# A change to a kernel

A Trainium2 kernel in raw Bass. Each change is traced through the code before it is run; then its result is given, and at the end why.

## The inputs

From the reference program:

~~~python
D_MODEL = 1024
BATCH = 1
SEQ = 1024
DEPTH = 1
DEC_BATCH = 1
DEC_SEQ = 32
PAST_LEN = 2048
CHUNK = 64
N_META = 16
D_LRU = 512
LRU_BLOCKS = 8
LRU_BLOCK = D_LRU // LRU_BLOCKS
CONV_W = 4
LRU_C = 8.0
MLSTM_HEADS = 4
MLSTM_HEAD_DIM = 128
D_MLSTM = MLSTM_HEADS * MLSTM_HEAD_DIM
D_MIX = D_LRU + D_MLSTM
D_IN = 2 * D_LRU + 4 * D_MLSTM + 2 * MLSTM_HEADS
PEER_HEADS = 8
PEER_KEYS = 128
PEER_EXPERTS = PEER_KEYS * PEER_KEYS
PEER_QDIM = 256
PEER_HALF = PEER_QDIM // 2
PEER_TOPK = 16
PEER_BLOCK = 128
EPS = 1e-6
kernel_name = 'hymba_rglru_mlstm_peer_stream_step'
~~~

The reference program's inputs, by name, type and shape:

~~~text
x_prompt: float32 [1, 1024, 1024]
x_sample: float32 [1, 32, 1024]
state_conv: float32 [1, 1, 3, 512]
state_lru: float32 [1, 1, 512]
state_mlstm_c: float32 [1, 1, 4, 128, 128]
state_mlstm_n: float32 [1, 1, 4, 128]
state_mlstm_m: float32 [1, 1, 4]
meta_tokens: float32 [16, 1024]
w_in: float32 [1, 1024, 3080]
b_gates: float32 [1, 8]
conv_w: float32 [1, 4, 512]
conv_b: float32 [1, 512]
lru_wa: float32 [1, 8, 64, 64]
lru_ba: float32 [1, 512]
lru_wx: float32 [1, 8, 64, 64]
lru_bx: float32 [1, 512]
lru_lambda: float32 [1, 512]
mlstm_norm: float32 [1, 512]
w_out: float32 [1, 1024, 1024]
norm_mix: float32 [1, 1024]
norm_ffn: float32 [1, 1024]
peer_wq: float32 [1, 1024, 2048]
peer_keys1: float32 [1, 128, 128]
peer_keys2: float32 [1, 128, 128]
peer_u: float32 [1, 16384, 1024]
peer_v: float32 [1, 16384, 1024]
norm_final: float32 [1024]
~~~

## The kernel

This version passes the check below. Parts that the changes do not touch are left out, as marked.

~~~python
import numpy as np
import concourse.bass as bass
from concourse import mybir
from contextlib import ExitStack
D_MODEL = 1024
SEQ = 1024
SAMPLE = 32
META = 16
D_LRU = 512
HEADS = 4
HEAD = 128
CONV_W = 4
D_IN = 2 * D_LRU + 4 * HEADS * HEAD + 2 * HEADS
PEER_HEADS = 8
TOPK = 16
P = 128
CM = D_MODEL // P
FT = D_LRU // P
BLOCKS = SEQ // P
EPS = 1e-6
GELU_CUBIC = 0.044715
# ... lines 22 to 35 stand in the diff
OUT_PARTS = WIDE_PARTS + tuple(7 + t for t in WIDE_PARTS)
T_XL, T_GATES, T_GL, T_Q, T_K, T_V, T_O = 37, 43, 45, 52, 59, 66, 73
# ... lines 38 to 40 left out
T_LRU = 55
T_CHUNK = 74
# ... lines 43 to 48 stand in the diff
MIXER_LEAD = 3
def spread(ap, axis, n):
    shape = list(ap.shape)
    shape[axis] = n
    return ap.to_broadcast(shape)
def is_count(v, number):
    return isinstance(v, int) and v == number
def program(nc, x_prompt, x_sample, meta, w_in, vecs, conv_w, b_gates, lru_wa, lru_wx, w_out, ffn_row, final_row,
            wq, keys, peer_u, peer_v, conv0, lru0, c0, m0, y_prompt, y_sample, conv_out, lru_out, c_out, m_out):
    fp32, u32 = mybir.dt.float32, mybir.dt.uint32
    ALU, ACT, AX = mybir.AluOpType, mybir.ActivationFunctionType, mybir.AxisListType
    ctx = ExitStack()
    with ctx:
        def sb(name, shape, dt=fp32):
            return ctx.enter_context(nc.sbuf_tensor(name, shape, dt))
        def sem(name):
            return ctx.enter_context(nc.semaphore(name))
        win = sb("win", [P, CM, D_IN])
        wout = sb("wout", [P, CM, D_MODEL])
# ... lines 68 to 74 stand in the diff
        bg = sb("bg", [HEADS, 2])
        ident = sb("ident", [P, P])
        mask = sb("mask", [P, P])
        rep = sb("rep", [P, SAMPLE])
# ... lines 79 to 85 left out
        ring = sb("ring", [P, RING, D_MODEL])
        xcur = sb("xcur", [P, D_MODEL])
        idx = sb("idx", [P, PEER_HEADS * TOPK], u32)
# ... lines 89 to 97 stand in the diff
        xl = sb("xl", [P, FT, CONV_W - 1 + P])
        G = sb("G", [P, FT, P])
# ... lines 100 to 111 left out
        stat = sb("stat", [P, 9])
        hstat = sb("hstat", [P, HEADS])
        tops = sb("tops", [P, 2, TOPK])
        topi = sb("topi", [P, 2, TOPK], u32)
        ci = sb("ci", [P, 3, TOPK], u32)
# ... lines 117 to 123 stand in the diff
        t1 = xn[:, 0:512].rearrange("p (f t) -> p f t", f=FT)
        t2 = xn[:, 512:1024].rearrange("p (f t) -> p f t", f=FT)
# ... lines 126 to 142 left out
        acc = ctx.enter_context(nc.psum_tensor("acc", [P, D_MODEL], fp32))
        bank = [ctx.enter_context(nc.psum_tensor(f"bank{b}", [P, 512], fp32)) for b in range(6)]
        bA, bB, bC, bD, bE, bF = bank
        def by4(b):
            return b[:, :].rearrange("p (f t) -> p f t", f=FT)
# ... lines 148 to 150 left out
        s_rows_bc = sem("s_rows_bc")
# ... lines 152 to 157 left out
        s_row = [sem(f"s_row{r}") for r in range(RING)]
        s_y_out = sem("s_y_out")
        s_state_out = sem("s_state_out")
        s_zero = sem("s_zero")
        s_blocks = sem("s_blocks")
        s_const = sem("s_const")
        s_pool = sem("s_pool")
        s_setup = sem("s_setup")
        s_setup_e, s_setup_l, s_setup_a = sem("s_setup_e"), sem("s_setup_l"), sem("s_setup_a")
# ... lines 167 to 173 stand in the diff
        s_gl_ps, s_gl, s_gl_arg, s_gl_exp = sem("s_gl_ps"), sem("s_gl"), sem("s_gl_arg"), sem("s_gl_exp")
        s_ri_ps, s_ri_exp, s_r, s_a, s_m2, s_mult, s_lru = (sem(f"s_{n}") for n in ("ri_ps", "ri_exp", "r", "a", "m2", "mult", "lru"))
        s_q_ps, s_q, s_k_ps, s_k, s_v_ps, s_v = (sem(f"s_{n}") for n in ("q_ps", "q", "k_ps", "k", "v_ps", "v"))
        s_g_ps, s_fneg, s_fabs, s_fln, s_mrow, s_rows = (sem(f"s_{n}") for n in ("g_ps", "fneg", "fabs", "fln", "mrow", "rows"))
        s_dg, s_cols_ps, s_cols, s_bc_ps, s_qd, s_wmask, s_w = (sem(f"s_{n}") for n in ("dg", "cols_ps", "cols", "bc_ps", "qd", "wmask", "w"))
        s_kt_ps, s_kw, s_s_ps, s_p, s_num_ps, s_num, s_c_ps, s_c = (sem(f"s_{n}") for n in ("kt_ps", "kw", "s_ps", "p", "num_ps", "num", "c_ps", "c"))
        s_o_ps, s_o, s_hsq, s_hrs, s_ym, s_ym_ps, s_ymT = (sem(f"s_{n}") for n in ("o_ps", "o", "hsq", "hrs", "ym", "ym_ps", "ymT"))
        s_out_ps, s_h2, s_rstd2, s_xn2, s_x2_ps, s_x2 = (sem(f"s_{n}") for n in ("out_ps", "h2", "rstd2", "xn2", "x2_ps", "x2"))
        s_qp_ps, s_q2, s_score, s_topk, s_gmax, s_gate, s_sel = (sem(f"s_{n}") for n in ("qp_ps", "q2", "score", "topk", "gmax", "gate", "sel"))
        s_qs_tile, s_qrow, s_qs_ps, s_q2s, s_score_s = (sem(f"s_{n}") for n in ("qs_tile", "qrow", "qs_ps", "q2s", "score_s"))
        s_rows_ps, s_rowbuf = sem("s_rows_ps"), sem("s_rowbuf")
        s_pool_turn, s_dve_turn, s_sp_turn = sem("s_pool_turn"), sem("s_dve_turn"), sem("s_sp_turn")
        s_dve, s_act = sem("s_dve"), sem("s_act")
        def streams_before(b):
            return 0 if b is None else b + 1
        def experts_before(b):
            return 0 if b is None else b * P + SAMPLE
        def heads_before(b):
            return 0 if b is None else b * PEER_HEADS + SAMPLE // TOPK
        def n_experts(b):
# ... lines 194 to 211 stand in the diff
        def projected(v):
            return 1 if is_count(v, 0) or is_count(v, 1) else v
# ... lines 214 to 220 stand in the diff
            w_cols = w_in.rearrange("(c p) n -> p c n", p=P)
            def load_win(g):
                lo, hi = 512 * g, min(512 * g + 512, D_IN)
                sp.dma_start(win[:, :, lo:hi], w_cols[:, :, lo:hi]).then_inc(s_win[g], 16)
            def held():
                sp.sem_inc(s_sp_turn, 1)
            def load_wq(b, tiles):
                for ft in tiles:
                    if ft < 2:
                        sp.wait_ge(s_ym_ps, streams_before(b) + 1)
                    else:
                        sp.wait_ge(s_qp_ps, b * 16 + ft - 1)
                    held()
                    sp.dma_start(wq_buf[ft % 2][:, :, :], wq[ft]).then_inc(s_wq[ft % 2], 16)
# ... lines 235 to 241 left out
            def store_y(b, dst):
                sp.wait_ge(s_y, streams_before(b) + 1)
                held()
                sp.dma_start(dst, xn[0:n_experts(b), :]).then_inc(s_y_out, 16)
# ... lines 246 to 252 stand in the diff
            sp.dma_start(xn[SAMPLE:BOTH, :], meta).then_inc(s_x, 16)
            sp.dma_start(vec[:, :], vecs).then_inc(s_small, 16)
# ... lines 255 to 263 left out
            for half in range(2):
                lo = half * 64
                sp.dma_start(wa[lo:lo + 64, :, lo:lo + 64], lru_wa[half]).then_inc(s_blocks, 16)
# ... lines 267 to 273 stand in the diff
                sp.dma_start(wq_s(ft), wq[ft]).then_inc(s_wq_s[ft], 16)
            store_states(0, 0, 0)
            for ft in range(QUERY_SLOTS, 2 * PEER_HEADS):
                sp.wait_ge(s_qs_tile, ft - QUERY_SLOTS + 1)
# ... lines 278 to 294 stand in the diff
        def _(pool):
            pool.memset(wa[:, :, :], 0.0).then_inc(s_zero, 1)
            pool.memset(wx[:, :, :], 0.0).then_inc(s_zero, 1)
            pool.memset(ident[:, :], 0.0).then_inc(s_pool, 1)
            pool.memset(mask[:, :], 0.0).then_inc(s_pool, 1)
            pool.memset(rep[:, :], 0.0).then_inc(s_pool, 1)
# ... lines 301 to 306 left out
            pool.affine_select(out=ident[:, :], in_=ident[:, :], compare_op=ALU.not_equal, fill=1.0, base=0,
                               pattern=[[-1, P]], channel_multiplier=1).then_inc(s_const, 1)
            pool.affine_select(out=mask[:, :], in_=mask[:, :], compare_op=ALU.is_ge, fill=MASKED, base=0,
                               pattern=[[1, P]], channel_multiplier=-1).then_inc(s_const, 1)
            for q in range(COPIES):
# ... lines 312 to 346 stand in the diff
                return nc.tensor.matmul(out, lhsT, rhs, start=start, stop=stop)
            def project(out, lo, width, n):
# ... lines 349 to 366 left out
            def mixer(v, w, n, full, tick):
                if tick == T_XT:
                    if not is_count(v, 0):
# ... lines 370 to 378 stand in the diff
                        for c in range(CM):
                            last = nc.tensor.transpose(by4(bank[4 + c // 4])[:, c % 4, 0:m], xn[0:m, c * P:(c + 1) * P], ident[0:m, 0:m])
# ... lines 381 to 508 left out
                if tick - T_OUT in OUT_PARTS:
# ... lines 510 to 516 left out
                    for half in range(2):
# ... lines 518 to 523 stand in the diff
                    for c in range(CM):
                        last = nc.tensor.transpose(by4(bank[2 + c // 4])[:, c % 4, 0:n], xn[0:n, c * P:(c + 1) * P], ident[0:n, 0:n])
                    last.then_inc(s_x2_ps, 1)
            def query(b, head, step):
                half, part = divmod(step, 2)
                if not 0 <= step < 4:
                    return
                ft = 2 * head + half
                if part == 0:
                    if ft == 0:
                        pe.wait_ge(s_x2, streams_before(b) + 1)
                    if ft >= 2:
                        pe.wait_ge(s_q2, b * 16 + ft - 1)
                    pe.wait_ge(s_wq[half], b * 128 + 16 * head + 16)
                    for c in range(CM):
                        last = mm(bank[4 + half][:, 0:P], wq_buf[half][:, c, :], xT[:, c, :], start=c == 0, stop=c == CM - 1)
                    last.then_inc(s_qp_ps, 1)
                else:
                    if half == 0 and head >= 2:
                        pe.wait_ge(s_topk, heads_before(b) + head - 1)
                    pe.wait_ge(s_q2, b * 16 + ft + 1)
                    mm(bank[2 * (head % 2) + half][:, 0:P], q2[:, half, :], keysT[:, half, :]).then_inc(s_score, 1)
            def query_sample(tick):
                ft = tick - T_SAMPLE_Q
                if 0 <= ft < 2 * PEER_HEADS:
                    if ft == 0:
                        pe.wait_ge(s_x2, 1)
                    pe.wait_ge(s_wq_s[ft % QUERY_SLOTS], ft // QUERY_SLOTS * 16 + 16)
                    group, at = divmod(ft, 2 * COPIES)
                    q, half = divmod(at, 2)
# ... lines 554 to 557 left out
                for group in range(2):
# ... lines 559 to 564 left out
                    if tick == T_SAMPLE_Q + 8 * group + 11:
                        pe.wait_ge(s_q2s, group + 1)
                        for half in range(2):
                            last = mm(acc[:, 512 * group + P * half:512 * group + P * half + P], q2_s[:, half, :], keysT[:, half, :])
# ... lines 569 to 597 stand in the diff
                mixer(1, 1, META, False, tick)
                query_sample(tick)
# ... lines 600 to 627 stand in the diff
            def link(ins):
                count[0] += 1
                ins.then_inc(s_act, 1)
                act.wait_ge(s_act, count[0])
# ... lines 632 to 634 left out
            def a(out, in_, func, **kw):
                return nc.scalar.activation(out, in_, func, **kw)
# ... lines 637 to 642 left out
            def mixer(v, w, n, full, tick):
                m = BOTH if is_count(v, 0) else n
                if is_count(v, 0):
# ... lines 646 to 653 left out
                    if tick == T_K:
                        rows_out(bF, 512, "k")
# ... lines 656 to 663 stand in the diff
                    a(xn[0:m, :], xn[0:m, :], ACT.Copy, scale=stat[0:m, 2:3]).then_inc(s_xn, 1)
# ... lines 665 to 760 left out
            def query(b, head, step):
                half = (step - 1) // 2
                if step in (1, 3):
                    ft = 2 * head + half
                    act.wait_ge(s_qp_ps, b * 16 + ft + 1)
                    if ft >= 2:
                        act.wait_ge(s_score, b * 16 + ft - 1)
                    a(q2[:, half, :], bank[4 + half][:, 0:P], ACT.Copy).then_inc(s_q2, 1)
                if step == 7:
                    weigh(head, heads_before(b) + head + 1)
# ... lines 771 to 781 left out
            def take_over(b):
                act.wait_ge(s_xn2, streams_before(b) + 1)
                act.wait_ge(s_x2, streams_before(b) + 1)
                if b is None:
                    for q in range(COPIES):
                        last = a(xcur[SAMPLE * q:SAMPLE * q + SAMPLE, :], xn[0:SAMPLE, :], ACT.Copy)
                else:
# ... lines 789 to 819 stand in the diff
            a(sp_t[:, 2, :], sp_t[:, 1, :], ACT.Ln, bias=1.0).then_inc(s_setup_l, 1)
            for tick in range(T_MIXER, BLOCK_TICKS):
# ... lines 822 to 826 left out
            for step in range(TOPK + MIXER_LEAD):
# ... lines 828 to 864 stand in the diff
            count = [0]
            def link(ins):
                count[0] += 1
                ins.then_inc(s_dve, 1)
                dve.wait_ge(s_dve, count[0])
                return ins
            def held():
# ... lines 872 to 875 left out
            tt, ts, stt = dve.tensor_tensor, dve.tensor_scalar, dve.scalar_tensor_tensor
# ... lines 877 to 911 left out
            def choose(scores, temps, hh, chosen, step):
# ... lines 913 to 920 left out
                if step == 2:
# ... lines 922 to 924 left out
                    ts(gmax[:, hh:hh + 1], gate[:, TOPK * hh:TOPK * hh + 1], -1.0, None, ALU.mult).then_inc(s_gmax, 1)
# ... lines 926 to 928 left out
                    pick(0, temps)
# ... lines 930 to 947 stand in the diff
                for group in range(2):
                    step = tick - (T_SAMPLE_Q + 8 * group + 12)
# ... lines 950 to 954 left out
            def mixer(v, w, n, full, tick):
# ... lines 956 to 1077 left out
                if tick == T_CHUNK + 14:
                    link(tt(t1[0:n, :, :], t1[0:n, :, :], sigo[0:n, :, :], ALU.mult))
                    dve.wait_ge(s_hrs, w + 1)
                    tt(t1[0:n, :, :], t1[0:n, :, :], spread(hstat[0:n, :].unsqueeze(2), 2, HEAD), ALU.mult).then_inc(s_ym, 1)
                if tick == T_NORM2:
                    dve.wait_ge(s_out_ps, w + 1)
                    dve.wait_ge(s_xn, projected(v))
                    for half in range(2):
# ... lines 1086 to 1095 stand in the diff
                    dve.wait_ge(s_xcur, streams_before(b) + 1)
                dve.wait_ge(s_row[slot], arrived)
# ... lines 1098 to 1134 stand in the diff
            dve.wait_ge(s_state_out, 64)
# ... lines 1136 to 1139 left out
            dve.wait_ge(s_reset, 1)
            for tick in range(T_MIXER, BLOCK_TICKS):
# ... lines 1142 to 1183 stand in the diff
    from concourse.bass_utils import run_bass_kernel_spmd
    a = {k: np.asarray(v) for k, v in inputs.items()}
# ... lines 1186 to 1236 left out
~~~

## The check

Each version is built for the chip and then run in the instruction-level simulator with its race detector on. The run must end, and the outputs must be finite and agree with the reference within bounds. A version can fail by a data race, a semaphore race, a deadlock, NaN or inf, wrong values, a read of memory that it has not written, or a refusal by the build. The simulator fills memory that was never written with NaN and refuses most reads of bytes that still belong to an earlier tile.

## Change 1, to the kernel above

~~~diff
--- before.py
+++ after.py
@@ -22,14 +22,17 @@
 GELU_SCALE = -2.0 * (2.0 / np.pi) ** 0.5
 COPIES = P // SAMPLE
 RING = 8
-DIAGS = 4
+SETS = 4
+GROUPS = 4
+LAG = 8
+HALF = 64
 QUERY_SLOTS = 5
 VECS = 5 * FT + CM
 MASKED = -1.0e30
 HEAD_TICKS = TOPK
 BLOCK_TICKS = PEER_HEADS * HEAD_TICKS
 QUERY_TICKS = 5
-T_QUERY = 1
+T_QUERY = 1 - LAG
 T_NORM, T_XT, T_XT_OUT = 30, 35, 36
 PARTS = (0, 2, 4, 5)
 WIDE_PARTS = (0, 2, 3, 5)
@@ -43,6 +46,8 @@
 T_OUT = 91
 T_NORM2 = 105
 T_QUERY0 = 110
+T_HCUR = 3
+T_IDXF, T_IDX = 60, 106
 T_MIXER = T_NORM
 T_SAMPLE_Q = 30
 MIXER_PACE = 5
@@ -68,7 +73,7 @@
         wa = sb("wa", [P, FT, P])
         wx = sb("wx", [P, FT, P])
         keysT = sb("keysT", [P, 2, P])
-        ffn_bc = sb("ffn_bc", [P, D_MODEL])
+        ffn8 = sb("ffn8", [CM, P])
         final_bc = sb("final_bc", [P, D_MODEL])
         vec = sb("vec", [P, VECS])
         cw = sb("cw", [P, FT, CONV_W])
@@ -89,9 +94,12 @@
         gate = sb("gate", [P, PEER_HEADS * TOPK])
         dots = sb("dots", [P, PEER_HEADS * TOPK])
         coef = sb("coef", [P, PEER_HEADS * TOPK])
-        gl_a = sb("gl_a", [P, TOPK])
-        gl_b = sb("gl_b", [P, TOPK])
-        diag = sb("diag", [P, DIAGS, P])
+        gl_a = sb("gl_a", [P, HALF])
+        wz = sb("wz", [P, SETS * P + SAMPLE])
+        idxf = sb("idxf", [P, P])
+        idxv = sb("idxv", [P, P], u32)
+        coefT = sb("coefT", [P, P])
+        hcur = sb("hcur", [P, D_MODEL])
         h = sb("h", [P, D_MODEL])
         xn = sb("xn", [P, D_MODEL])
         xT = sb("xT", [P, CM, P])
@@ -117,7 +125,7 @@
         eh = sb("eh", [P, 2, TOPK])
         gmax = sb("gmax", [P, PEER_HEADS])
         gsum = sb("gsum", [P, PEER_HEADS])
-        ginv = sb("ginv", [P, 1])
+        ginv = sb("ginv", [P, PEER_HEADS // 2])
         qT, kT = qk[:, 0:FT, :], qk[:, FT:2 * FT, :]
         sigo = qk[:, 0:FT, :]
         t3, t4 = t34[:, 0:FT, :], t34[:, FT:2 * FT, :]
@@ -167,7 +175,9 @@
         s_reset = sem("s_reset")
         s_xcur = sem("s_xcur")
         s_dot, s_arg, s_gexp, s_coef = sem("s_dot"), sem("s_arg"), sem("s_gexp"), sem("s_coef")
-        s_diag, s_vsum, s_acc0 = sem("s_diag"), sem("s_vsum"), sem("s_acc0")
+        s_wz, s_wz0, s_vsum, s_acc0 = sem("s_wz"), sem("s_wz0"), sem("s_vsum"), sem("s_acc0")
+        s_idxf, s_it_ps, s_idxv = sem("s_idxf"), sem("s_it_ps"), sem("s_idxv")
+        s_ct_ps, s_ct, s_hcur, s_ffn_ps = sem("s_ct_ps"), sem("s_ct"), sem("s_hcur"), sem("s_ffn_ps")
         s_acc_out, s_rstd_y, s_y = sem("s_acc_out"), sem("s_rstd_y"), sem("s_y")
         s_xn, s_xt_ps, s_xt = sem("s_xn"), sem("s_xt_ps"), sem("s_xt")
         s_xl_ps, s_xl, s_xc = sem("s_xl_ps"), sem("s_xl"), sem("s_xc")
@@ -194,18 +204,24 @@
             return SAMPLE if b is None else P
         def column(b, e):
             return P - SAMPLE + e if b is None else e
+        def groups_before(b):
+            return 0 if b is None else b * 2 + SAMPLE // TOPK
+        def sets_before(b):
+            return 0 if b is None else b * (P // GROUPS) + SAMPLE
+        def token_of(i):
+            return SAMPLE * (i % GROUPS) + i // GROUPS
         def row_of(which, b, e):
-            turn, lead = 2 * P // RING, (2 * SAMPLE + TOPK) // RING
+            head, first, turn = 2 * SAMPLE - TOPK, (2 * SAMPLE + P) // RING, 2 * P // RING
             if b is None:
                 before, place = 0, 2 * e + TOPK + 1 if which else e if e < TOPK else 2 * e - TOPK
             elif which:
-                before, place = lead + b * turn, 2 * e + 1
-                if is_count(b, BLOCKS - 1) and e >= P - TOPK:
-                    place = e + P - TOPK
-            elif e >= TOPK:
-                before, place = lead + b * turn, 2 * e - 2 * TOPK
+                before, place = first + b * turn, 2 * e + LAG + 1 if e < P - LAG else e + P
+                if is_count(b, BLOCKS - 1):
+                    place = e
+            elif is_count(b, 0):
+                before, place = 0, head + (2 * e if e < TOPK else e + TOPK)
             else:
-                before, place = lead + (b - 1) * turn, 2 * (P - TOPK) + 2 * e
+                before, place = first + (b - 1) * turn, e if e < LAG else 2 * e - LAG
             return place % RING, (before + place // RING + 1) * 16
         def rows_count(name):
             return ("xl", "gates", "gl", "q", "k").index(name) + 1
@@ -214,7 +230,7 @@
         def tokens_of(v, n):
             return slice(SAMPLE, SAMPLE + n) if is_count(v, 1) else slice(0, n)
         def looped(v):
-            return not isinstance(v, int)
+            return not isinstance(v, int) or v > 2
         block = ctx.enter_context(nc.Block())
         @block.sync
         def _(sp):
@@ -246,7 +262,7 @@
             def load_x(b, block):
                 sp.wait_ge(s_xcur, streams_before(b))
                 held()
-                sp.wait_ge(s_y_out, 16 * b)
+                sp.wait_ge(s_y_out, 16 if is_count(b, 1) else b * 16 - 16)
                 held()
                 sp.dma_start(xn[:, :], block).then_inc(s_x, 16)
             sp.dma_start(xn[0:SAMPLE, :], x_sample).then_inc(s_x, 16)
@@ -267,7 +283,7 @@
                 sp.dma_start(wx[lo:lo + 64, :, lo:lo + 64], lru_wx[half]).then_inc(s_blocks, 16)
             for g in (6, 1, 2, 3, 4, 5):
                 load_win(g)
-            sp.dma_start(ffn_bc[:, :], spread(ffn_row, 0, P)).then_inc(s_rows_bc, 16)
+            sp.dma_start(ffn8[:, :], ffn_row.rearrange("o (c t) -> (o c) t", c=CM)).then_inc(s_rows_bc, 16)
             sp.dma_start(final_bc[:, :], spread(final_row, 0, P)).then_inc(s_rows_bc, 16)
             sp.dma_start(wout[:, :, :], w_out.rearrange("(c p) n -> p c n", p=P)).then_inc(s_wout, 16)
             for ft in range(QUERY_SLOTS):
@@ -278,17 +294,21 @@
                 sp.dma_start(wq_s(ft), wq[ft]).then_inc(s_wq_s[ft % QUERY_SLOTS], 16)
             sp.wait_ge(s_lru, 2)
             sp.dma_start(xn[:, :], x_prompt[0:P, :]).then_inc(s_x, 16)
-            load_wq(0, range(10))
+            load_wq(0, range(12))
             store_y(None, y_sample)
-            with sp.Fori(0, BLOCKS - 1) as b:
+            load_x(1, x_prompt[P:2 * P, :])
+            load_wq(0, range(12, 16))
+            load_wq(1, range(10))
+            with sp.Fori(1, BLOCKS - 1) as b:
                 load_wq(b, range(10, 12))
                 load_x(b + 1, x_prompt[bass.ds(b * P + P, P), :])
                 load_wq(b, range(12, 16))
                 load_wq(b + 1, range(10))
-                store_y(b, y_prompt[bass.ds(b * P, P), :])
+                store_y(b - 1, y_prompt[bass.ds(b * P - P, P), :])
             load_wq(BLOCKS - 1, range(10, 16))
             store_states(1, BLOCKS + 1, BLOCKS)
-            store_y(BLOCKS - 1, y_prompt[(BLOCKS - 1) * P:BLOCKS * P, :])
+            for b in (BLOCKS - 2, BLOCKS - 1):
+                store_y(b, y_prompt[b * P:(b + 1) * P, :])
             sp.wait_ge(s_state_out, 128)
             sp.wait_ge(s_y_out, 16 * (BLOCKS + 1))
         @block.gpsimd
@@ -312,35 +332,48 @@
                 pool.affine_select(out=rep[:, :], in_=rep[:, :], compare_op=ALU.not_equal, fill=1.0,
                                    base=-SAMPLE * q, pattern=[[-1, SAMPLE]], channel_multiplier=1).then_inc(s_pool, 1)
                 pool.wait_ge(s_pool, 4 + q)
-            pool.memset(diag[:, :, :], 0.0).then_inc(s_const, 1)
             U, V = 0, 1
             def gathers(order, held):
                 for place, (which, b, e) in enumerate(order):
                     if which == U and e % TOPK == 0:
                         pool.wait_ge(s_sel, heads_before(b) + e // TOPK + 1)
-                    old = order[place - RING] if place >= RING else held[place] if held else None
-                    if old:
-                        pool.wait_ge((s_dot, s_vsum)[old[0]], experts_before(old[1]) + old[2] + 1)
+                    if which == V and e == 0 and b is not None:
+                        pool.wait_ge(s_idxv, b + 1)
+                    if place >= RING:
+                        old, ob, oe = order[place - RING]
+                        pool.wait_ge((s_dot, s_vsum)[old], experts_before(ob) + oe + 1)
+                    elif held:
+                        for done, count in held[place]:
+                            pool.wait_ge(done, count)
+                            pool.sem_inc(s_pool_turn, 1)
                     if b is None and which == U and e == QUERY_SLOTS:
                         pool.wait_ge(s_sel, SAMPLE // TOPK)
                         pool.wait_ge(s_k_ps, 2)
                     pool.sem_inc(s_pool_turn, 1)
                     slot, _ = row_of(which, b, e)
+                    if which == V and b is not None:
+                        at = idxv[:, token_of(e):token_of(e) + 1]
+                    else:
+                        at = idx[:, column(b, e):column(b, e) + 1]
                     pool.indirect_dma_start(
                         out=ring[:, slot, :], out_offset=None, in_=(peer_u, peer_v)[which],
-                        in_offset=bass.IndirectOffsetOnAxis(ap=idx[:, column(b, e):column(b, e) + 1], axis=0)).then_inc(s_row[slot], 16)
+                        in_offset=bass.IndirectOffsetOnAxis(ap=at, axis=0)).then_inc(s_row[slot], 16)
             def side_by_side(b, ticks):
                 return [x for t in ticks for x in ((U, b, t), (V, b, t - TOPK))]
-            def over(b):
-                last = (None, SAMPLE - TOPK) if is_count(b, 0) else (b - 1, P - TOPK)
-                return [x for t in range(TOPK) for x in ((U, b, t), (V, last[0], last[1] + t))]
+            def over():
+                return [x for t in range(TOPK) for x in ((U, 0, t), (V, None, SAMPLE - TOPK + t))]
+            def period(b, last):
+                both = [x for t in range(LAG, P) for x in ((U, b, t), (V, last, t - LAG))]
+                return [(U, b, t) for t in range(LAG)] + both + [(V, last, i) for i in range(P - LAG, P)]
+            def before_period(b):
+                return [((s_dot, b * P + (SAMPLE - RING + t + 1)), (s_vsum, b * P + (SAMPLE - P - LAG + t + 1))) for t in range(RING)]
             pool.wait_ge(s_qs_tile, 2 * PEER_HEADS)
             first = [(U, None, t) for t in range(TOPK)] + side_by_side(None, range(TOPK, SAMPLE))
-            gathers(first + over(0), None)
-            with pool.Fori(0, BLOCKS - 1) as b:
-                gathers(side_by_side(b, range(TOPK, P)) + over(b + 1), over(b)[-RING:])
+            gathers(first + over() + [(U, 0, t) for t in range(TOPK, P)], None)
+            with pool.Fori(1, BLOCKS - 1) as b:
+                gathers(period(b, b - 1), before_period(b))
             b = BLOCKS - 1
-            gathers(side_by_side(b, range(TOPK, P)) + [(V, b, j) for j in range(P - TOPK, P)], over(b)[-RING:])
+            gathers(period(b, b - 1) + [(V, b, i) for i in range(P)], before_period(b))
         @block.tensor
         def _(pe):
             def mm(out, lhsT, rhs, start=True, stop=True):
@@ -370,9 +403,12 @@
                         pe.wait_ge(s_c, v)
                         pe.wait_ge(s_lru, v)
                     else:
-                        pe.wait_ge(s_const, 7)
+                        pe.wait_ge(s_const, 6)
                     if looped(v):
                         pe.wait_ge(s_q2, (w - 1) * 16)
+                        if not is_count(w, 2):
+                            pe.wait_ge(s_idxv, w - 2)
+                            pe.wait_ge(s_ct, w - 2)
                     if full:
                         pe.wait_ge(s_xn, projected(v))
                         m = BOTH if is_count(v, 0) else n
@@ -518,6 +554,13 @@
                         last = mm(bank[half][0:n, :], y, wout[:, c, 512 * half:512 * half + 512], start=c == 0, stop=c == CM - 1)
                     if c == CM - 1:
                         last.then_inc(s_out_ps, 1)
+                if tick == T_NORM2 + 1:
+                    if is_count(v, 0):
+                        pe.wait_ge(s_rows_bc, 32)
+                    pe.wait_ge(s_h2, w + 1)
+                    for c in range(CM):
+                        last = mm(by4(bank[c // 4])[0:n, c % 4, :], spread(ident[0:CM, c:c + 1], 1, n), ffn8[:, :])
+                    last.then_inc(s_ffn_ps, 1)
                 if tick == T_NORM2 + 3:
                     pe.wait_ge(s_xn2, w + 1)
                     pe.wait_ge(s_c, v + 1)
@@ -569,29 +612,67 @@
                         last.then_inc(s_score_s, 1)
             def take_up(b):
                 n = n_experts(b)
-                pe.wait_ge(s_h2, streams_before(b) + 1)
                 if b is None:
+                    pe.wait_ge(s_h2, 1)
                     pe.wait_ge(s_topk, 2)
                 else:
+                    pe.wait_ge(s_hcur, b + 1)
                     pe.wait_ge(s_acc_out, streams_before(b))
+                held = h if b is None else hcur
                 for half in range(2):
-                    last = mm(acc[0:n, 512 * half:512 * half + 512], ident[0:n, 0:n], h[0:n, 512 * half:512 * half + 512], stop=False)
+                    last = mm(acc[0:n, 512 * half:512 * half + 512], ident[0:n, 0:n], held[0:n, 512 * half:512 * half + 512], stop=False)
                 last.then_inc(s_acc0, 1)
-            def expert_sum(b, j):
-                n = n_experts(b)
-                slot, arrived = row_of(1, b, j)
+            def sample_sum(j):
+                slot, arrived = row_of(1, None, j)
                 pe.wait_ge(s_row[slot], arrived)
-                pe.wait_ge(s_diag, experts_before(b) + j + 1)
+                pe.wait_ge(s_wz, j + 1)
                 for half in range(2):
-                    last = mm(acc[0:n, 512 * half:512 * half + 512], diag[:, j % DIAGS, 0:n],
-                              ring[:, slot, 512 * half:512 * half + 512], start=False, stop=j == n - 1)
+                    last = mm(acc[0:SAMPLE, 512 * half:512 * half + 512], wz[:, P * (j % SETS):P * (j % SETS) + SAMPLE],
+                              ring[:, slot, 512 * half:512 * half + 512], start=False, stop=j == SAMPLE - 1)
                 last.then_inc(s_vsum, 1)
-            def beside(b, tick, more):
+            def token_sum(b, i):
+                m, g = divmod(i, GROUPS)
+                slot, arrived = row_of(1, b, i)
+                if g == 0:
+                    pe.wait_ge(s_wz, sets_before(b) + m + 1)
+                pe.wait_ge(s_row[slot], arrived)
+                at = P * (m % SETS) + SAMPLE * (g + 1) - 1 - m
+                for half in range(2):
+                    last = mm(acc[SAMPLE * g:SAMPLE * g + SAMPLE, 512 * half:512 * half + 512], wz[:, at:at + SAMPLE],
+                              ring[:, slot, 512 * half:512 * half + 512], start=False, stop=m == P // GROUPS - 1)
+                last.then_inc(s_vsum, 1)
+            def turn_idx(b):
+                if not is_count(b, 0):
+                    pe.wait_ge(s_idxv, b)
+                pe.wait_ge(s_idxf, b + 1)
+                nc.tensor.transpose(bE[:, P:2 * P], idxf[:, :], ident[:, :]).then_inc(s_it_ps, 1)
+            def turn_coef(b):
+                pe.wait_ge(s_coef, groups_before(b) + 2)
+                nc.tensor.transpose(bE[:, 2 * P:3 * P], coef[:, :], ident[:, :]).then_inc(s_ct_ps, 1)
+            def queries(b, tick):
                 for head in range(1, PEER_HEADS):
                     query(b, head, tick - T_QUERY - QUERY_TICKS * (head - 1))
+            def beside(b, tick, more):
+                queries(b, tick)
                 if more:
                     mixer(b + 3, b + 2, P, True, tick)
                     query(b + 1, 0, tick - T_QUERY0)
+                if tick == T_IDX:
+                    turn_idx(b)
+            def period(b, last, more):
+                for tick in range(P):
+                    if tick >= LAG:
+                        token_sum(last, tick - LAG)
+                    beside(b, tick, more)
+            def close(b, last, more):
+                for k in range(LAG):
+                    if last is not None:
+                        token_sum(last, P - LAG + k)
+                    if more:
+                        queries(b + 1, k - LAG)
+                    if k == LAG - 2:
+                        turn_coef(b)
+                take_up(b)
             for tick in range(T_MIXER, BLOCK_TICKS):
                 mixer(0, 0, SAMPLE, True, tick)
             for tick in range(T_MIXER, BLOCK_TICKS):
@@ -600,28 +681,25 @@
             take_up(None)
             for step in range(TOPK + MIXER_LEAD):
                 if step >= MIXER_LEAD:
-                    expert_sum(None, step - MIXER_LEAD)
+                    sample_sum(step - MIXER_LEAD)
                 for t in range(T_MIXER + MIXER_PACE * step, T_MIXER + MIXER_PACE * (step + 1)):
                     mixer(2, 1, P, True, t)
                     query(0, 0, t - T_QUERY0)
-            for tick in range(TOPK):
-                expert_sum(None, SAMPLE - TOPK + tick)
-                beside(0, tick, False)
-            take_up(0)
-            with pe.Fori(0, BLOCKS - 1) as b:
-                for tick in range(TOPK, BLOCK_TICKS):
-                    expert_sum(b, tick - TOPK)
-                    beside(b, tick, True)
-                for tick in range(TOPK):
-                    expert_sum(b, P - TOPK + tick)
-                    beside(b + 1, tick, False)
-                take_up(b + 1)
+            for tick in range(-LAG, TOPK):
+                if tick >= 0:
+                    sample_sum(SAMPLE - TOPK + tick)
+                queries(0, tick)
+            for tick in range(TOPK, P):
+                beside(0, tick, True)
+            close(0, None, True)
+            with pe.Fori(1, BLOCKS - 1) as b:
+                period(b, b - 1, True)
+                close(b, b - 1, True)
             b = BLOCKS - 1
-            for tick in range(TOPK, BLOCK_TICKS):
-                expert_sum(b, tick - TOPK)
-                beside(b, tick, False)
-            for j in range(P - TOPK, P):
-                expert_sum(b, j)
+            period(b, b - 1, False)
+            close(b, b - 1, False)
+            for i in range(P):
+                token_sum(b, i)
         @block.scalar
         def _(act):
             count = [0]
@@ -656,8 +734,8 @@
                 if full and tick == T_NORM:
                     act.wait_ge(s_x, 32 if is_count(v, 0) else 16 * v + 16)
                     junk = h[:, :] if n == P else t34[0:m, :, :].rearrange("p f t -> p (f t)")
-                    if n == P:
-                        act.wait_ge(s_acc0, w)
+                    if is_count(v, 2):
+                        act.wait_ge(s_acc0, 1)
                     link(a(junk, xn[0:m, :], ACT.Square, accum_out=stat[0:m, 0:1]))
                     a(h[0:n, :], xn[0:n, :], ACT.Copy)
                     link(rstd(m, 0, D_MODEL))
@@ -789,31 +867,68 @@
                     act.wait_ge(s_dot, experts_before(b))
                     last = a(xcur[:, :], xn[:, :], ACT.Copy)
                 last.then_inc(s_xcur, 1)
+            def keep_h(b):
+                if not is_count(b, 0):
+                    act.wait_ge(s_acc0, b + 1)
+                a(hcur[:, :], h[:, :], ACT.Copy).then_inc(s_hcur, 1)
             def gelu_exp(b, g):
-                act.wait_ge(s_arg, heads_before(b) + g + 1)
-                a(gl_a[:, :], gl_a[:, :], ACT.Exp, scale=GELU_SCALE).then_inc(s_gexp, 1)
-            def diagonal(b, j):
+                width = TOPK if b is None else HALF
+                act.wait_ge(s_arg, groups_before(b) + g + 1)
+                a(gl_a[:, 0:width], gl_a[:, 0:width], ACT.Exp, scale=GELU_SCALE).then_inc(s_gexp, 1)
+            def sample_weights(j):
                 if j % TOPK == 0:
-                    act.wait_ge(s_coef, heads_before(b) + j // TOPK + 1)
-                if b is not None or j >= DIAGS:
-                    act.wait_ge(s_vsum, experts_before(b) + j - DIAGS + 1)
-                a(diag[:, j % DIAGS, 0:n_experts(b)], rep[:, :] if b is None else ident[:, :], ACT.Copy,
-                  scale=coef[:, column(b, j):column(b, j) + 1]).then_inc(s_diag, 1)
+                    act.wait_ge(s_coef, j // TOPK + 1)
+                if j >= SETS:
+                    act.wait_ge(s_vsum, j - SETS + 1)
+                a(wz[:, P * (j % SETS):P * (j % SETS) + SAMPLE], rep[:, :], ACT.Copy, scale=coef[:, column(None, j):column(None, j) + 1]).then_inc(s_wz, 1)
+            def token_weights(b, m):
+                if m == 0 and is_count(b, 0):
+                    act.wait_ge(s_wz0, 1)
+                elif m == 0:
+                    act.wait_ge(s_ct, b + 1)
+                act.wait_ge(s_vsum, experts_before(b) + GROUPS * (m - SETS + 1))
+                to = wz[:, P * (m % SETS):P * (m % SETS) + P].rearrange("p (g c) -> p g c", g=GROUPS)[:, :, SAMPLE - 1]
+                a(to, coefT[:, :].rearrange("p (g m) -> p g m", g=GROUPS)[:, :, m], ACT.Copy).then_inc(s_wz, 1)
+            def turned_coef(b):
+                act.wait_ge(s_ct_ps, b + 1)
+                a(coefT[:, :], bE[:, 2 * P:3 * P], ACT.Copy).then_inc(s_ct, 1)
             def finish(b):
                 n = n_experts(b)
                 act.wait_ge(s_vsum, experts_before(b) + n)
+                if is_count(b, BLOCKS - 2) or is_count(b, BLOCKS - 1):
+                    act.wait_ge(s_y_out, 16 * b + 16)
                 y = xn[0:n, :]
                 link(a(y, acc[0:n, :], ACT.Square, accum_out=stat[0:n, 6:7]))
                 a(y, acc[0:n, :], ACT.Copy).then_inc(s_acc_out, 1)
                 rstd(n, 6, D_MODEL).then_inc(s_rstd_y, 1)
-            def beside(b, tick, more):
+            def queries(b, tick):
                 for head in range(1, PEER_HEADS):
                     query(b, head, tick - T_QUERY - QUERY_TICKS * (head - 1))
+            def beside(b, tick, more):
+                queries(b, tick)
                 if more:
                     mixer(b + 3, b + 2, P, True, tick)
                     query(b + 1, 0, tick - T_QUERY0)
+                if tick == HALF + 1:
+                    gelu_exp(b, 0)
+            def period(b, last, more):
+                for tick in range(P):
+                    if tick % GROUPS == 2:
+                        token_weights(last, tick // GROUPS)
+                    if tick == T_HCUR:
+                        keep_h(b)
+                    beside(b, tick, more)
+            def close(b, last, more):
+                gelu_exp(b, 1)
+                if more:
+                    take_over(b + 1)
+                    for k in range(LAG):
+                        queries(b + 1, k - LAG)
+                turned_coef(b)
+                if last is not None:
+                    finish(last)
             nc.scalar.preload_act_table_set("natural_log_exp_and_others")
-            act.wait_ge(s_const, 7)
+            act.wait_ge(s_const, 6)
             act.wait_ge(s_setup_a, 1)
             a(sp_t[:, 1, :], sp_t[:, 1, :], ACT.Exp, scale=-1.0).then_inc(s_setup_e, 1)
             act.wait_ge(s_setup_e, 1)
@@ -828,37 +943,31 @@
                 if step == MIXER_LEAD:
                     gelu_exp(None, 0)
                 if step >= MIXER_LEAD:
-                    diagonal(None, step - MIXER_LEAD)
+                    sample_weights(step - MIXER_LEAD)
                 for t in range(T_MIXER + MIXER_PACE * step, T_MIXER + MIXER_PACE * (step + 1)):
                     mixer(2, 1, P, True, t)
                     query(0, 0, t - T_QUERY0)
             take_over(0)
+            keep_h(0)
             gelu_exp(None, 1)
-            for tick in range(TOPK):
-                diagonal(None, SAMPLE - TOPK + tick)
-                beside(0, tick, False)
+            for tick in range(-LAG, TOPK):
+                if tick >= 0:
+                    sample_weights(SAMPLE - TOPK + tick)
+                queries(0, tick)
             finish(None)
-            with act.Fori(0, BLOCKS - 1) as b:
+            for tick in range(TOPK, P):
+                beside(0, tick, True)
+            close(0, None, True)
+            with act.Fori(1, BLOCKS - 1) as b:
                 restart()
-                for tick in range(TOPK, BLOCK_TICKS):
-                    if tick % TOPK == 0:
-                        gelu_exp(b, tick // TOPK - 1)
-                    diagonal(b, tick - TOPK)
-                    beside(b, tick, True)
-                take_over(b + 1)
-                gelu_exp(b, PEER_HEADS - 1)
-                for tick in range(TOPK):
-                    diagonal(b, P - TOPK + tick)
-                    beside(b + 1, tick, False)
-                finish(b)
+                period(b, b - 1, True)
+                close(b, b - 1, True)
             restart()
             b = BLOCKS - 1
-            for tick in range(TOPK, BLOCK_TICKS + TOPK):
-                if tick % TOPK == 0:
-                    gelu_exp(b, tick // TOPK - 1)
-                diagonal(b, tick - TOPK)
-                if tick < BLOCK_TICKS:
-                    beside(b, tick, False)
+            period(b, b - 1, False)
+            close(b, b - 1, False)
+            for m in range(P // GROUPS):
+                token_weights(b, m)
             finish(b)
         @block.vector
         def _(dve):
@@ -930,18 +1039,15 @@
                 if step == 4:
                     pick(1, temps)
                     stt(idx[:, mine], eh[:, 0, :], float(P), eh[:, 1, :], ALU.mult, ALU.add).then_inc(s_sel, 1)
-            def query(b, head, step, tick):
+            def query(b, head, step):
                 step -= 4
                 if not 0 <= step < 5:
                     return
                 if step < 2:
                     dve.wait_ge(s_score, b * 16 + 2 * head + 1 + step)
                     held()
-                if step == 4:
-                    if tick >= TOPK and head > 0:
-                        dve.wait_ge(s_acc0, streams_before(b) + 1)
-                    elif not is_count(b, 0):
-                        dve.wait_ge(s_vsum, experts_before(b - 1) + TOPK * head + TOPK)
+                if step == 4 and is_count(b, 0) and head >= PEER_HEADS - 2:
+                    dve.wait_ge(s_vsum, SAMPLE)
                 pair_of = [bank[2 * (head % 2) + half][:, 0:P] for half in range(2)]
                 choose(pair_of, choice, head, heads_before(b) + head + 1, step)
             def query_sample(tick):
@@ -1086,10 +1192,12 @@
                         last = tt(h[0:n, 512 * half:512 * half + 512], bank[half][0:n, :], h[0:n, 512 * half:512 * half + 512], ALU.add)
                     last.then_inc(s_h2, 1)
                 if tick == T_NORM2 + 2:
-                    if is_count(v, 0):
-                        dve.wait_ge(s_rows_bc, 32)
                     dve.wait_ge(s_rstd2, w + 1)
-                    stt(xn[0:n, :], h[0:n, :], stat[0:n, 5:6], ffn_bc[0:n, :], ALU.mult, ALU.mult).then_inc(s_xn2, 1)
+                    dve.wait_ge(s_ffn_ps, w + 1)
+                    for half in range(2):
+                        last = stt(xn[0:n, 512 * half:512 * half + 512], h[0:n, 512 * half:512 * half + 512], stat[0:n, 5:6],
+                                   bank[half][0:n, :], ALU.mult, ALU.mult)
+                    last.then_inc(s_xn2, 1)
             def dot(b, e):
                 slot, arrived = row_of(0, b, e)
                 if e == 0:
@@ -1098,37 +1206,78 @@
                 row = ring[:, slot, :]
                 stt(row, row, 1.0, xcur[:, :], ALU.mult, ALU.mult, accum_out=dots[:, column(b, e):column(b, e) + 1]).then_inc(s_dot, 1)
             def gelu_arg(b, g):
-                first = column(b, TOPK * g)
-                d = dots[:, first:first + TOPK]
-                dve.wait_ge(s_dot, experts_before(b) + TOPK * g + TOPK)
-                link(tt(gl_a[:, :], d, d, ALU.mult))
-                link(ts(gl_a[:, :], gl_a[:, :], GELU_CUBIC, 1.0, ALU.mult, ALU.add))
-                link(tt(gl_a[:, :], gl_a[:, :], d, ALU.mult))
-                ts(gl_a[:, :], gl_a[:, :], -50.0, None, ALU.max).then_inc(s_arg, 1)
-                dve.wait_ge(s_gate, heads_before(b) + g + 1)
-                link(dve.reciprocal(ginv[:, :], gsum[:, first // TOPK:first // TOPK + 1]))
-                link(stt(gl_b[:, :], d, ginv[:, :], gate[:, first:first + TOPK], ALU.mult, ALU.mult))
+                width = TOPK if b is None else HALF
+                heads = width // TOPK
+                first = column(b, width * g)
+                d, c, x = dots[:, first:first + width], coef[:, first:first + width], gl_a[:, 0:width]
+                dve.wait_ge(s_dot, experts_before(b) + width * (g + 1))
+                link(tt(x, d, d, ALU.mult))
+                link(ts(x, x, GELU_CUBIC, 1.0, ALU.mult, ALU.add))
+                link(tt(x, x, d, ALU.mult))
+                ts(x, x, -50.0, None, ALU.max).then_inc(s_arg, 1)
+                dve.wait_ge(s_gate, heads_before(b) + heads * (g + 1))
+                if b is not None and g == 0 and not is_count(b, 0):
+                    dve.wait_ge(s_ct_ps, b)
+                link(dve.reciprocal(ginv[:, 0:heads], gsum[:, first // TOPK:first // TOPK + heads]))
+                link(tt(c, d, gate[:, first:first + width], ALU.mult))
+                by_head = c.rearrange("p (h k) -> p h k", h=heads)
+                link(tt(by_head, by_head, spread(ginv[:, 0:heads].unsqueeze(2), 2, TOPK), ALU.mult))
             def coefficients(b, g):
-                dve.wait_ge(s_gexp, heads_before(b) + g + 1)
-                link(ts(gl_a[:, :], gl_a[:, :], 1.0, None, ALU.add))
-                link(dve.reciprocal(gl_a[:, :], gl_a[:, :]))
-                tt(coef[:, column(b, TOPK * g):column(b, TOPK * g) + TOPK], gl_a[:, :], gl_b[:, :], ALU.mult).then_inc(s_coef, 1)
-            def dots_of(b, e):
-                dot(b, e)
+                width = TOPK if b is None else HALF
+                first = column(b, width * g)
+                c, x = coef[:, first:first + width], gl_a[:, 0:width]
+                dve.wait_ge(s_gexp, groups_before(b) + g + 1)
+                link(ts(x, x, 1.0, None, ALU.add))
+                link(dve.reciprocal(x, x))
+                tt(c, c, x, ALU.mult).then_inc(s_coef, 1)
+            def sample_dot(e):
+                dot(None, e)
                 if e % TOPK == TOPK - 1:
-                    gelu_arg(b, e // TOPK)
+                    gelu_arg(None, e // TOPK)
             def finish(b):
                 n = n_experts(b)
                 dve.wait_ge(s_rstd_y, streams_before(b) + 1)
                 y = xn[0:n, :]
                 stt(y, y, stat[0:n, 8:9], final_bc[0:n, :], ALU.mult, ALU.mult).then_inc(s_y, 1)
+            def float_idx(b):
+                dve.wait_ge(s_sel, heads_before(b) + PEER_HEADS)
+                if not is_count(b, 0):
+                    dve.wait_ge(s_it_ps, b)
+                dve.tensor_copy(idxf[:, :], idx[:, :]).then_inc(s_idxf, 1)
+            def turned_idx(b):
+                dve.wait_ge(s_it_ps, b + 1)
+                if not is_count(b, 0):
+                    dve.wait_ge(s_vsum, experts_before(b))
+                ts(idxv[:, :], bE[:, P:2 * P], 1.0, None, ALU.mult).then_inc(s_idxv, 1)
+            def queries(b, tick):
+                for head in range(1, PEER_HEADS):
+                    query(b, head, tick - T_QUERY - QUERY_TICKS * (head - 1))
             def beside(b, tick, more):
-                for head in range(1, PEER_HEADS):
-                    query(b, head, tick - T_QUERY - QUERY_TICKS * (head - 1), tick)
+                queries(b, tick)
                 if more:
                     mixer(b + 3, b + 2, P, True, tick)
-                    query(b + 1, 0, tick - T_QUERY0, tick)
-            dve.wait_ge(s_const, 7)
+                    query(b + 1, 0, tick - T_QUERY0)
+                if tick == HALF:
+                    gelu_arg(b, 0)
+                if tick == HALF + 2:
+                    coefficients(b, 0)
+                if tick == T_IDXF:
+                    float_idx(b)
+            def period(b, more):
+                for tick in range(P):
+                    dot(b, tick)
+                    beside(b, tick, more)
+            def close(b, last, more):
+                gelu_arg(b, 1)
+                for k in range(LAG):
+                    if k == 1:
+                        coefficients(b, 1)
+                    if more:
+                        queries(b + 1, k - LAG)
+                if last is not None:
+                    finish(last)
+                turned_idx(b)
+            dve.wait_ge(s_const, 6)
             setup()
             for tick in range(T_MIXER, BLOCK_TICKS):
                 mixer(0, 0, SAMPLE, True, tick)
@@ -1142,42 +1291,36 @@
                 mixer(1, 1, META, False, tick)
                 query_sample(tick)
             for e in range(TOPK):
-                dots_of(None, e)
+                sample_dot(e)
             for step in range(TOPK + MIXER_LEAD):
                 if step == MIXER_LEAD:
                     coefficients(None, 0)
                 if step >= MIXER_LEAD:
-                    dots_of(None, TOPK + step - MIXER_LEAD)
+                    sample_dot(TOPK + step - MIXER_LEAD)
                 for t in range(T_MIXER + MIXER_PACE * step, T_MIXER + MIXER_PACE * (step + 1)):
                     mixer(2, 1, P, True, t)
-                    query(0, 0, t - T_QUERY0, t)
-            for tick in range(TOPK):
-                dots_of(0, tick)
+                    query(0, 0, t - T_QUERY0)
+            for tick in range(-LAG, TOPK):
+                if tick >= 0:
+                    dot(0, tick)
                 if tick == 0:
                     coefficients(None, 1)
-                beside(0, tick, False)
+                queries(0, tick)
             finish(None)
-            with dve.Fori(0, BLOCKS - 1) as b:
+            dve.wait_ge(s_vsum, SAMPLE)
+            dve.memset(wz[:, :], 0.0).then_inc(s_wz0, 1)
+            for tick in range(TOPK, P):
+                dot(0, tick)
+                beside(0, tick, True)
+            close(0, None, True)
+            with dve.Fori(1, BLOCKS - 1) as b:
                 restart()
-                for tick in range(TOPK, BLOCK_TICKS):
-                    if tick % TOPK == 0:
-                        coefficients(b, tick // TOPK - 1)
-                    dots_of(b, tick)
-                    beside(b, tick, True)
-                for tick in range(TOPK):
-                    if tick == 0:
-                        coefficients(b, PEER_HEADS - 1)
-                    dots_of(b + 1, tick)
-                    beside(b + 1, tick, False)
-                finish(b)
+                period(b, True)
+                close(b, b - 1, True)
             restart()
             b = BLOCKS - 1
-            for tick in range(TOPK, BLOCK_TICKS):
-                if tick % TOPK == 0:
-                    coefficients(b, tick // TOPK - 1)
-                dots_of(b, tick)
-                beside(b, tick, False)
-            coefficients(b, PEER_HEADS - 1)
+            period(b, False)
+            close(b, b - 1, False)
             finish(b)
 def kernel(**inputs):
     import concourse.bacc as bacc
~~~

### Trace

1. The hunks in order.
- Constants: DIAGS goes; SETS, GROUPS, LAG=8 and HALF come; T_QUERY becomes -7.
- SBUF: ffn_bc, diag and gl_b go. ffn8, wz [P,544], idxf, idxv, coefT and hcur come; gl_a and ginv widen.
- Semaphores: s_diag goes; s_wz, s_wz0, s_idxf, s_it_ps, s_idxv, s_ct_ps, s_ct, s_hcur and s_ffn_ps come.
- `row_of` and `looped` are rewritten; `groups_before`, `sets_before` and `token_of` come.
- SP: block 0 is peeled; y stores run one block late.
- Pool: the diag memset goes; V rows are gathered by token through idxv.
- PE: ffn broadcast into bank 0/1, `token_sum` into acc quadrants, turns into bE.
- ACT: hcur, wz and coefT writes. DVE: half-block gelu, idx turning, wz memset.

2. Ring places. Gathers before the loop: 16 + 32 + 32 + 112 = 192, or 24 turns; `first` = (64+128)//8 = 24. U(0,e) sits at 48+2e for e<16 and 64+e after it, matching `head`. In a period U(b,8) has place 8 and V(last,0) place 9 = 2*0+LAG+1. V(last,120) has place 248 = 120+P, and the period has 256 places, which is `turn`=32. The final V(7,i) starts at turn 24+7*32. All agree.

3. Slot reuse over the loop edge. For b=1, place t replaces U(0,120+t), so s_dot must reach 153+t; the code waits 128+25+t. For b=2 it replaces V(0,120+t), s_vsum 153+t; the code waits 256-103+t. Equal.

4. Weight layout. Set m%4 holds coefficients at columns 32g+31. `token_sum` takes 32 columns from 32(g+1)-1-m, so position m is the coefficient. With m=0, g=3 the last column is 158; the next set's live column is 159, so it is not touched. Set 3 ends at 539 <544. The output row is 32g+m = token_of(4m+g), and idxv uses that same token, so the values match. Each sum uses K=128 and its own column quadrant. `take_up` starts all four quadrants with start=True, and the later sums accumulate.

5. Who orders the zeroing of wz? `if m == 0 and is_count(b, 0)` never holds: the calls pass a loop expression, then 6 and 7. So s_wz0 has no effective waiter. The other branch waits s_ct >= 1 for block 0. That comes after PE's turn_coef, which waits s_coef, incremented by DVE instructions queued after the memset. VectorE is strict FIFO, and those coefficient instructions stand behind many linked, waited ones. The memset waits `s_vsum, SAMPLE`, so no sample matmul still reads wz.

6. Set reuse: token_weights(b,0) waits experts_before(b)-12, covering the previous block's m=28. s_wz begins at 32 and adds 32 per block, as sets_before says.

7. Index turning. Head 7 of block b is chosen at tick 31; float_idx runs at 60, and head 0 of b+1 is written at 118, after dots up to 118 have consumed their gathers. Sample V gathers read columns 96 to 127; heads 6 and 7 of block 0 wait `s_vsum, SAMPLE`. idxv is overwritten only after `s_vsum, experts_before(b)`. Indices up to 16383 are exact in fp32.

8. Coefficients. Half 0 runs at tick 64 after 64 dots; coef is rewritten after `s_ct_ps, b`. gate and gsum of heads 4..7 are read in close, before those heads are chosen again. coefT is rewritten and read on ACT, with s_ct waited.

9. hcur and h. `keep_h(0)` follows take_over(0), which waits s_xn2. `keep_h(b)` waits s_acc0 b+1, i.e. take_up(b-1). It precedes tick 30, where ACT overwrites h. `take_up(None)` reading h is covered by `is_count(v, 2)` waiting s_acc0 1.

10. xn and SP. load_x(2) waits s_y_out 16, and finish(0) happens only in close(1). load_x(3) waits 32. finish(6) waits 112 and finish(7) waits 128, after seven and eight stores. Does SP block? load_wq(b+1,9) needs tile 7, at tick 5 of the next period; store_y(b-1) follows, and xn is needed at tick 30. Tile 12 is needed at tick 18, and load_x before it waits only on `take_over(b)`, which stands in the previous `close`, and on a store already issued. For b=0, tile 11 needs tile 9 at tick 10; store_y(None) needs finish after tick 15; tile 12 is used at tick 18. No cycle.

11. ACT's turned_coef waits PE k=6, which needs coefficients(b,1) at DVE k=1. take_up(b) then waits finish(b-1), whose s_vsum is met at k=7. No cycle.

12. ffn: the stationary is ident column c broadcast [8,n], the moving ffn8 [8,128], the result row c on every partition. Banks 0 and 1 are free after `s_h2`. The stt has one PSUM input, which is legal. Transposing x2 waits s_xn2, so the scores at 111 come later.

13. Bank 4 has new sharers. At k=6 PE writes tile 4 of block b+1 into bE[:,0:P], then turn_coef writes bE[:,2P:3P] with no s_q2 wait. ACT's `a(q2..., bank[4 + half]...)` waits only s_qp_ps. The bytes are disjoint, but the bank and quadrants are the same, and nothing orders that read against the transpose. Likewise `turned_idx` reads bE[:,P:2P] while PE at tick 3 may write tile 6 to bE[:,0:P], having waited only s_q2 and s_wq. The Trainium skill's PSUM page says a TensorE write beside another engine's access to one bank × quadrant is a collision, even on disjoint columns.

14. Do the bytes themselves race? bE[P:2P] and [2P:3P] are overwritten at T_XT, which waits s_idxv and s_ct of w-2; in period 7 turn_idx waits s_idxv 7 and turn_coef follows s_wz waits implying s_ct 7. start=True clears bits of the bank, not data, so the turned values survive.

15. Space: removed 4096+2048+64; added 512+192+2176+512*3+4096+12. The net is +2316 bytes per partition; the full total cannot be formed, as declarations are left out. s_const drops by exactly the removed memset.

16. Weighing: counts, slots, values and byte-level order all close. The one real exposure is the same-bank overlap of step 13, which is a fault if the check orders PSUM by bank rather than by bytes. The riskiest value path is wz after its memset, closed by `act.wait_ge(s_ct, b + 1)`. The forecast leans to a pass, with a bank conflict as the main alternative.

Verdict before the run: it passes the check (chance of passing: 60 in 100).

### Result

The version failed with a data race.

~~~text
PsumBankConflict: PSUM bank conflict (core 0): Activation READ(bank4) and the earlier PE WRITE(bank4) both use PSUM bank 6, partitions 0-31, and nothing orders them: the earlier instruction is PE instruction #1068 and engine Activation is only synchronized with PE instructions through #1067.
Prior Instruction I-6527 :  PE Matmult wait:S[s_coef]>=4 out=[dt.float32@bank4_set+256:[[512, 128], [1, 128]]] in=[dt.float32@ident_set:[[128, 128], [1, 128]], dt.float32@coef_set:[[128, 128], [1, 128]]] start_tensor_calc=True stop_tensor_calc=True is_transpose=True tile_size=(128, 128) tile_position=(0, 0)  update:S[s_ct_ps]++1
Current Instruction I-9170 : ACT Activation wait:S[s_score]>=19 out=[dt.float32@G_set:[[512, 128], [1, 128]]] in=[dt.float32@bank4_set:[[512, 128], [1, 128]], 0, 1, 0] func=ActivationFunctionType.Copy  update:S[s_q2]++1
~~~

## Trying a fix

Step 13 found it: `turn_coef(0)` (`s_coef>=4`) at k=6 meets ACT's tile-4 read (`s_score>=19`) in bank4. `turned_idx` has the same gap against `turn_coef`, ACT's reads and tile 6. All bank4 accesses around `close` need one order; waiting for `s_q2` alone leaves `turned_idx` exposed.

~~~diff
--- before.py
+++ after.py
@@ -671,6 +671,7 @@
                     if more:
                         queries(b + 1, k - LAG)
-                    if k == LAG - 2:
+                    if k == LAG - 1:
                         turn_coef(b)
+                pe.wait_ge(s_idxv, b + 1)
                 take_up(b)
             for tick in range(T_MIXER, BLOCK_TICKS):
@@ -1247,4 +1248,5 @@
             def turned_idx(b):
                 dve.wait_ge(s_it_ps, b + 1)
+                dve.wait_ge(s_ct, b + 1)
                 if not is_count(b, 0):
                     dve.wait_ge(s_vsum, experts_before(b))
~~~

At k=7 the tile-4 score waits for ACT's copy, so the transpose follows that read. Then `s_ct` orders `turned_idx` after ACT's second read, and `s_idxv` holds PE before tile 6. The new PE wait could deadlock, but `turned_idx` needs only sums and scores issued before it. Memory and counts stay unchanged. Conflicts in left-out mixer lines or in later blocks remain the main risk, which leaves a pass likely. Chance of passing: 77 in 100.

The patched version passed the check.

The run confirms that no bank conflict is left under the check; the patched version was not run on a chip. The patch cures the fault. "The same gap" holds against `turn_coef` and ACT's reads up to `turned_coef` in block 0 only; later, `finish(last)` covers both, so only tile 6 and ACT's copy of it stayed open. The try's words "only sums and scores" are too narrow: `turned_idx` also needs, among others, the transposes of `turn_idx` and `turn_coef` and ACT's `turned_coef`, but none of these waits for anything behind the new PE wait. No run tested the `s_ct` or `s_idxv` wait alone. The latter also holds `take_up` and tile 5, giving up that overlap with `turned_idx`.

## Why change 1 failed

The deciding rule is in both the message and the PSUM page of the Trainium skill: two engines must be ordered per bank × quadrant, even on disjoint columns. Before the change, the printed query lines put only tiles in this bank, and from `ft >= 2` on each tile waited through s_q2 for ACT's copy of the tile before it in the same bank.

On a chip, the page says, overlapping accesses raise `PSUM_COLLISION` and readers mostly get wrong data. Whether these accesses overlap in time there is not run.

The trace in hindsight. Step 13 found the exact pair and stated the page's rule. Its words that ACT's read waits only s_qp_ps are inexact: for `ft >= 2` it also waits s_score, but that count does not cover the transpose either. Step 16 then discounted the finding: "a fault if the check orders PSUM by bank rather than by bytes". The page had already ruled out disjoint columns as a defence. Step 14's finding that the bytes survive answers another question and could not offset it.

Step 11 closed the ACT/PE exchange for deadlock only. It did not use the fact that ACT's read of tile 4 precedes `turned_coef`.

Step 13's second suspicion was also sound but incomplete. In `close(0, None, True)`, `turned_idx` waits for s_it_ps alone, so tile 4 and `turn_coef` at k=6 were unordered against it as well as tile 6 at tick 3. In later blocks it also waits `s_vsum, experts_before(b)`, which PE reaches only at k=7, so there those two writes were covered and tile 6 remained. No run showed that conflict by itself; the patched version orders these accesses in every block.

To carry over. When a transpose or matmul is placed in spare columns of a PSUM bank already in use, check for every other engine's access to that bank × quadrant that its wait count covers the new instruction, or that the new instruction waits for that access. Disjoint columns close nothing, and such a finding should decide the forecast.
